# A change to a kernel

A Trainium2 kernel in Tile. Each change is traced through the code before it is run; then its result is given, and at the end why.

## The inputs

From the reference program:

~~~python
D_MODEL = 2048
BATCH = 1
SEQ = 256
DEPTH = 2
N_MIXERS = 4
HEAD_DIM = 128
N_SB_HEADS = D_MODEL // HEAD_DIM
N_FOX_HEADS = D_MODEL // HEAD_DIM
SWA_HEAD_DIM = 64
N_SWA_HEADS = D_MODEL // SWA_HEAD_DIM
N_SWA_KV_HEADS = N_SWA_HEADS // 8
WINDOW = 128
MLA_HEADS = D_MODEL // 128
Q_LORA = D_MODEL // 4
KV_LORA = D_MODEL // 8
QK_NOPE = 128
QK_ROPE = 64
V_HEAD = 128
ROPE_THETA = 10000.0
MEM_LEN = 256
MEM_HEADS = 4
MEM_HEAD_DIM = 128
D_FF = ((8 * D_MODEL // 3 + 255) // 256) * 256
CONV_WIDTH = 3
NUM_BUCKETS = 32
MAX_DISTANCE = 128
Q_BLOCK = 128
EPS = 1e-6
SB_W = N_SB_HEADS * HEAD_DIM
FOX_W = N_FOX_HEADS * HEAD_DIM
SWA_W = N_SWA_HEADS * SWA_HEAD_DIM
SWA_KV_W = N_SWA_KV_HEADS * SWA_HEAD_DIM
MLA_W = MLA_HEADS * V_HEAD
MEM_W = MEM_HEADS * MEM_HEAD_DIM
kernel_name = 'hybrid_interleaved_sb_fox_swa_mla'
~~~

The reference program's inputs, by name, type and shape:

~~~text
x: float32 [1, 256, 2048]
mem: float32 [1, 256, 2048]
positions: int32 [1, 256]
rel_bias: float32 [32, 32]
attn_norm: float32 [2, 2048]
mem_norm: float32 [2, 2048]
w_mem_kv: float32 [2, 2048, 1024]
ffn_norm: float32 [2, 2048]
ffn_w_up: float32 [2, 2048, 11264]
ffn_conv_w: float32 [2, 3, 11264]
ffn_conv_b: float32 [2, 11264]
ffn_w_down: float32 [2, 5632, 2048]
final_norm: float32 [2048]
sb_w_in: float32 [1, 2048, 6656]
sb_w_out: float32 [1, 2560, 2048]
fox_w_in: float32 [1, 2048, 6672]
fox_b_f: float32 [1, 16]
fox_w_out: float32 [1, 2560, 2048]
swa_w_in: float32 [0, 2048, 3072]
swa_sinks: float32 [0, 32]
swa_w_out: float32 [0, 2560, 2048]
mla_w_in: float32 [0, 2048, 1344]
mla_q_norm: float32 [0, 512]
mla_w_uq: float32 [0, 512, 3072]
mla_kv_norm: float32 [0, 256]
mla_w_ukv: float32 [0, 256, 4096]
mla_w_out: float32 [0, 2560, 2048]
~~~

## The kernel

This version passes the check below. Parts that the changes do not touch are left out, as marked.

~~~python
from contextlib import ExitStack
import concourse.bass as bass
import concourse.tile as tile
from concourse import mybir
from concourse._compat import with_exitstack
F32 = mybir.dt.float32
F32R = mybir.dt.float32r
BF16 = mybir.dt.bfloat16
AF = mybir.ActivationFunctionType
ALU = mybir.AluOpType
AX = mybir.AxisListType
P = 128
T = 256
HD = 128
MH = 4
EPS = 1e-6
SCALE = HD ** -0.5
NEG = -1e30
CW = 1024
SPARE = 7
AHEAD = 2
SHIFT = 16
RAW = 7
def thirds(nf):
    a = (nf + 2) // 3
    b = (nf - a + 1) // 2
    return [a, b, nf - a - b]
class Nothing:
    def __getattr__(self, name):
        return self
    def __call__(self, *args, **kwargs):
        return self
    def __getitem__(self, key):
        return self
class Ordered:
    def __init__(self, tc, engine):
        self.tc, self.engine, self.last = tc, engine, None
    def __getattr__(self, name):
        op = getattr(self.engine, name)
        def issue(*args, **kwargs):
            r = op(*args, **kwargs)
            if self.last is not None:
                self.tc.add_manual_dep(r.ins, self.last,
                                       mybir.DependencyInfo(mybir.DependencyClass.NoSync,
                                                            mybir.DependencyReason.DATA), reason="order")
            self.last = r.ins.name
            return r
        return issue
class Late:
    def __init__(self, trunk, items, lo, hi):
        self.trunk, self.items, self.lo, self.hi = trunk, items, lo, hi
    def __len__(self):
        return self.hi - self.lo
    def __iter__(self):
        for i in range(self.lo, self.hi):
            self.trunk.need(self.items, i + 1)
            yield self.items[i]
class Trunk:
    def __init__(self, ctx, tc, a, out, chunks):
        self.a, self.out = a, out
        self.KT = a["xT"].shape[1]
        self.NH = a["wq0"].shape[0]
        self.NF = a["wg0"].shape[0]
        self.chunks, self.moving, self.dry = (*chunks, False) if chunks is not None else ([], set(), True)
        if self.dry:
            no = Nothing()
            self.sp = self.act = self.dve = self.pool = self.pe = no
            self.cp = self.rawp = self.wp = self.padp = self.bigp = self.slots = no
            self.pairp = self.vp = self.sm = self.rp = self.acc = self.zp = self.misc = no
        else:
            nc = tc.nc
            self.sp, self.act, self.dve, self.pool, self.pe = (
                Ordered(tc, e) for e in (nc.sync, nc.scalar, nc.vector, nc.gpsimd, nc.tensor))
            pool = lambda n, b, **k: ctx.enter_context(tc.tile_pool(name=n, bufs=b, **k))
            psum = dict(space=bass.MemoryType.PSUM)
            self.padp = pool("pad", 1)
            self.bigp = pool("big", 1)
            self.wp = pool("w", 1)
            self.slots = pool("slots", MH + max(self.NH, self.KT) + SPARE)
            self.vp = pool("v", 1)
            self.pairp = pool("pair", 3)
            self.rawp = pool("raw", RAW)
            self.cp = pool("const", 1)
            self.sm = pool("small", 2)
            self.rp = pool("rp", 2)
            self.acc = pool("acc", 4, **psum)
# ... lines 87 to 90 left out
        self.chunk = self.loaded = self.copied = 0
        self.raws, self.ws, self.subs = {}, {}, []
    def nm(self, s):
        self.n += 1
        return f"{s}_{self.n}"
    def slot(self, dt=F32R, n=2 * T):
        return self.slots.tile([P, 2 * T], dt, tag="slot", name=self.nm("s"))[:, :n]
    def pair(self, dt=F32):
        return self.pairp.tile([P, 2, 384], dt, tag="pair", name=self.nm("p"))
    def small(self, tag, shape):
        return self.sm.tile(shape, F32, tag=tag, name=self.nm(tag))
    def acc_bank(self):
        return self.acc.tile([P, 2 * T], F32, tag="acc", name=self.nm("acc"))
    def misc_bank(self):
        return self.misc.tile([P, 2 * T], F32, tag="misc", name=self.nm("misc"))
    def pair_bank(self):
        return self.zp.tile([P, 2, 2 * T], F32, tag="zp", name=self.nm("zp"))
    def load(self, name, shape):
        t = self.cp.tile(shape, F32, tag=name, name=name)
        self.act.dma_start(t, self.a[name])
        return t
    def filled(self, name, value, n=P):
        t = self.cp.tile([P, n], F32, tag=name, name=name)
        self.pool.memset(t, value)
        return t
    def triangle(self, name, dt, op, inside, outside, cm, step, blocks=(0,)):
        n = (blocks[-1] + 1) * P
        t = self.slot(F32, n)
        self.pool.memset(t, inside)
        for b in blocks:
            d = t[:, b * P:(b + 1) * P]
            self.pool.affine_select(out=d, in_=d, compare_op=op, fill=outside, base=0, pattern=[[step, P]],
                                    channel_multiplier=cm)
        r = self.cp.tile([P, n], dt, tag=name, name=name)
        self.dve.tensor_copy(r, t)
        return r
    def consts(self):
        self.gains = self.load("gains", [P, 7, self.KT])
        self.mhalf = self.filled("mhalf", -0.5, 2)
        warm = self.small("ms", [P, 2])
        self.act.copy(warm, self.mhalf)
        self.ones = self.filled("ones", 1.0)
        self.ident = self.filled("ident", 0.0)
        self.pool.affine_select(out=self.ident, in_=self.ident, compare_op=ALU.not_equal, fill=1.0, base=0,
                                pattern=[[-1, P]], channel_multiplier=1)
    def late_consts(self):
        cp = self.cp
        self.cw = self.load("convw", [P, 2, 3, 2 * self.NF])
        self.cb = self.load("convb", [P, 2, 2 * self.NF])
        self.bf = self.load("bf", [P, P])
        self.identb = cp.tile([P, P], BF16, tag="identb", name="identb")
        self.dve.tensor_copy(self.identb, self.ident)
        self.negones = cp.tile([P, P], F32R, tag="negones", name="negones")
        self.dve.tensor_scalar(out=self.negones, in0=self.ones, scalar1=-1.0, scalar2=None, op0=ALU.mult)
        yield
        self.negL = self.triangle("negL", F32R, ALU.is_ge, -1.0, 0.0, 1, -1)
        yield
        self.mcausal = self.triangle("mcausal", BF16, ALU.is_ge, 0.0, NEG, 1, -1, (0, 1))
        yield
        self.U = self.triangle("U", F32, ALU.is_ge, 1.0, 0.0, -1, 1)
        self.fsum = cp.tile([P, P], F32, tag="fsum", name="fsum")
        self.pool.memset(self.fsum, 0.0)
        for r in range(0, 6 * self.NH, self.NH):
            for i in range(2):
                d = self.fsum[:, r:r + self.NH]
                self.pool.affine_select(out=d, in_=d, compare_op=ALU.not_equal, fill=1.0, base=-i * self.NH,
                                        pattern=[[-1, self.NH]], channel_multiplier=1)
        yield 3
        heads, self.gate_rows = [], []
        for i, name in enumerate(("queries", "keys")):
            t = cp.tile([P, self.NH], F32, tag=name, name=name)
            self.pool.memset(t, 0.0)
            for b in (0, 32, 64):
                self.pool.affine_select(out=t, in_=t, compare_op=ALU.not_equal, fill=1.0, base=-b - i * self.NH,
                                        pattern=[[-1, self.NH]], channel_multiplier=1)
            heads.append(t)
        yield 2
        for t, name in zip(heads, ("in_queries", "in_keys")):
            r = cp.tile([P, 1], F32, tag=name, name=name)
            self.dve.tensor_reduce(out=r, in_=t, axis=AX.X, op=ALU.add)
            self.gate_rows.append(r)
        self.head_rows = cp.tile([P, self.NH], F32, tag="head_rows", name="head_rows")
        self.dve.tensor_tensor(out=self.head_rows, in0=heads[0], in1=heads[1], op=ALU.add)
    def spawn(self, gen, delay=-1):
        self.bg.append([0, gen])
        if delay < 0:
            self.step(self.bg[-1])
        else:
            self.bg[-1][0] = delay
    def step(self, job):
        try:
            job[0] += next(job[1]) or 0
        except StopIteration:
            self.bg.remove(job)
    def tick(self):
        for job in list(self.bg):
            if job[0] > 0:
                job[0] -= 1
            else:
                self.step(job)
        for sub in self.subs:
            sub()
        self.subs = []
    def need(self, res, n):
        while len(res) < n:
            self.tick()
    def drain(self):
        while self.bg:
            self.tick()
    def load_chunk(self, i, pieces=1):
        src = self.chunks[i]
        n = src.shape[-1]
        raw = self.rawp.tile([P, CW], F32, tag="raw", name=self.nm("raw"))[:, :n]
        for j in range(pieces):
            s = slice(j * n // pieces, (j + 1) * n // pieces)
            self.sp.dma_start(raw[:, s], src[:, s])
        self.raws[i] = raw
    def weight(self, name, i):
        return self.wp.tile([P, CW + (SHIFT if name == "wl" else 0)], F32R, tag=f"{name}{i % (AHEAD + 1)}",
                            name=self.nm(name))
    def shift(self, i):
        return 0 if i in self.moving else SHIFT
    def split_pieces(self, i, pieces):
        raw = self.raws.pop(i)
        n = raw.shape[-1]
        wh, wl = self.weight("wh", i)[:, :n], self.weight("wl", i)[:, self.shift(i):self.shift(i) + n]
        self.ws[i] = (wh, wl)
        for j in range(pieces):
            s = slice(j * n // pieces, (j + 1) * n // pieces)
            self.act.copy(wh[:, s], raw[:, s])
            yield lambda s=s: self.dve.tensor_tensor(out=wl[:, s], in0=raw[:, s], in1=wh[:, s].bitcast(F32),
                                                     op=ALU.subtract)
    def split_chunk(self, i):
        self.subs.extend(self.split_pieces(i, 1))
    def stream(self, src, moving=False):
        if self.dry:
            if moving:
                self.moving.add(len(self.chunks))
            self.chunks.append(src)
            return Nothing(), Nothing()
        i = self.chunk
        self.chunk += 1
        last = len(self.chunks)
        last_load = min(i + AHEAD + RAW, self.loaded + 2, last)
        while self.loaded < last_load:
            self.load_chunk(self.loaded)
            self.loaded += 1
        while self.copied < min(i + AHEAD + 1, last):
            self.split_chunk(self.copied)
            self.copied += 1
        return self.ws.pop(i)
    def mm(self, out, l, r, start=False, stop=False):
        self.pe.matmul(out, l, r, start=start, stop=stop, skip_group_check=True)
    def mm3(self, out, lh, ll, rh, rl, start, stop):
        self.mm(out, lh, rh, start, False)
        self.mm(out, lh, rl, False, False)
        self.mm(out, ll, rh, False, stop)
    def colmm(self, ps, w, c0, acts, start, stop):
        wh, wl = w
        for i, x in enumerate(acts):
            s = slice((c0 + i) * P, (c0 + i + 1) * P)
            last = stop and i == len(acts) - 1
            self.mm(ps, wh[:, s], x, start and i == 0, last)
            self.mm(ps[:, :T], wl[:, s], x[:, :T], False, last)
            if i % 4 == 3 or i == len(acts) - 1:
                self.tick()
    def col_job(self, src, acts):
        per = CW // P
        for c in range(0, len(acts), per):
            part = acts[c:c + per]
            w = self.stream(src[:, c * P:(c + len(part)) * P])
            if c == 0:
                ps = self.acc_bank()
            self.colmm(ps, w, 0, part, c == 0, c + per >= len(acts))
        return ps
    def row_job(self, src, acts, before=None):
        nch = src.shape[0]
        for c in range(nch):
            wh, wl = self.stream(src[c], True)
            if before:
                before(c + 2)
            if c == 0:
                pss = [self.acc_bank() for _ in range(2)]
            for i in range(2):
                x = acts[2 * c + i]
                s = slice(i * 512, (i + 1) * 512)
                first, last = c == i == 0, c == nch - 1 and i == 1
                if before:
                    for j, (at, w) in enumerate(((0, wh), (T, wh), (0, wl))):
                        for b in range(2):
                            self.mm(pss[b], x[:, at + b * P:at + (b + 1) * P], w[:, s], first and j == 0,
                                    last and j == 2)
                else:
                    for b in range(2):
                        self.mm3(pss[b], x[:, b * P:(b + 1) * P], x[:, T + b * P:T + (b + 1) * P],
                                 wh[:, s], wl[:, s], first, last)
                self.tick()
        return pss
    def high(self, dst, src):
        self.act.copy(dst, src)
    def low(self, dst, src, high):
        self.dve.tensor_tensor(out=dst, in0=src, in1=high.bitcast(F32), op=ALU.subtract)
    def gain_high(self, dst, x, g):
        self.act.activation(dst[:, :T], x, AF.Copy, scale=g)
    def gain_low(self, dst, x, g):
        self.dve.scalar_tensor_tensor(out=dst[:, T:], in0=x, scalar=g, in1=dst[:, :T].bitcast(F32),
                                      op0=ALU.mult, op1=ALU.subtract)
    def new_ssq(self):
        return [self.rp.tile([P, T], F32, tag="ssq", name=self.nm("ssq"), bufs=1)]
    def square(self, ssq, x, k):
        sq = ssq[0] if k == 0 else self.slot(F32, T)
        self.act.activation(sq, x, AF.Square)
        return sq
    def add_square(self, ssq, sq, k):
        if k > 0:
            self.pool.tensor_tensor(out=ssq[0], in0=ssq[0], in1=sq, op=ALU.add)
        if k == self.KT - 1:
            ssq.append(None)
    def row_squares(self, name, ssq, lead):
        n = self.KT * P // 512
        part = self.small("part", [P, 2, n])
        pieces = [(b, q) for b in range(2) for q in range(n)]
        raws = []
        for j in range(len(pieces) + lead):
            if j < len(pieces):
                b, q = pieces[j]
                raws.append(self.slot(F32))
                self.sp.dma_start(raws[-1], self.a[name][b][:, q * 512:(q + 1) * 512])
            if j >= lead:
                b, q = pieces[j - lead]
                raw = raws[j - lead]
                self.act.activation(raw, raw, AF.Square, accum_out=part[:, b, q:q + 1])
            if j < len(pieces) + lead - 1:
                yield
        total = self.small("total", [P, 2])
        self.dve.tensor_reduce(out=total, in_=part, axis=AX.X, op=ALU.add)
        ssq.append(total)
    def rnorm(self, ssq, res, scaled=False, rows=False):
        while len(ssq) < (1 if rows else 2):
            yield
        if rows:
            sums = ssq[0]
        else:
            if ssq[1] is None:
                yield 1
            ps = self.misc_bank()
            parts = [sq for sq in ssq if sq is not None]
            for i, sq in enumerate(parts):
                for b in range(2):
                    self.mm(ps[:, b:b + 1], sq[:, b * P:(b + 1) * P], self.ones[:, 0:1], i == b == 0,
                            i == len(parts) - 1)
            yield
            sums = ps[:, 0:2]
        ms = self.small("ms", [P, 2])
        self.dve.tensor_scalar(out=ms, in0=sums, scalar1=1.0 / (self.KT * P), scalar2=EPS,
                               op0=ALU.mult, op1=ALU.add)
        rcol = self.small("rcol", [P, 2])
        self.pool.tensor_tensor(out=rcol, in0=ms, in1=self.mhalf, op=ALU.pow)
        yield
        if res is not None:
            res.append(rcol)
            yield
        self.rB_ps = ps = self.misc_bank()
        for b in range(2):
            self.mm(ps[:, b * P:(b + 1) * P], rcol[:, b:b + 1].to_broadcast([P, P]), self.ident, b == 0, True)
        yield
        rB = self.rp.tile([P, T], F32, tag="rB", name=self.nm("rB"))
        self.act.copy(rB, ps[:, :T])
        got = [rB]
        if scaled:
            rBs = self.rp.tile([P, T], F32, tag="rBs", name=self.nm("rBs"), bufs=1)
            self.dve.tensor_scalar(out=rBs, in0=rB, scalar1=SCALE, scalar2=None, op0=ALU.mult)
            got.append(rBs)
        res.extend(got)
    def halves(self, ps, rB):
        t = self.slot(F32, T)
        self.act.copy(t, ps[:, T:])
        self.dve.tensor_tensor(out=t, in0=ps[:, :T], in1=t, op=ALU.add)
        self.dve.tensor_tensor(out=t, in0=t, in1=rB, op=ALU.mult)
        return t
    def scaled_split(self, dst, ps, res, i):
        while len(res) <= i:
            yield
        t = self.halves(ps, res[i])
        yield
        self.high(dst[:, :T], t)
        yield
        self.low(dst[:, T:], t, dst[:, :T])
    def row_split(self, dst, pss, res):
        while not res:
            yield
        rcol = res[0]
        for b in range(2):
            s = rcol[:, b:b + 1]
            self.act.activation(dst[:, b, 0], pss[b], AF.Copy, scale=s)
            yield
            self.dve.scalar_tensor_tensor(out=dst[:, b, 1], in0=pss[b], scalar=s, in1=dst[:, b, 0].bitcast(F32),
                                          op0=ALU.mult, op1=ALU.subtract)
    def tri_values(self, v, hs, a_h, a_l, os_):
        ps = self.misc_bank()
        for i in range(2):
            q = ps[:, i * T:(i + 1) * T]
            h, l = a_h[:, i], a_l[:, i]
            self.mm3(q, v[:, 0, 0, hs[i]], v[:, 0, 1, hs[i]], h[:, :T], l[:, :T], i == 0, True)
            self.mm3(q[:, P:], v[:, 1, 0, hs[i]], v[:, 1, 1, hs[i]], h[:, T:], l[:, T:], False, True)
        yield from self.outputs(ps, os_)
    def outputs(self, ps, os_):
        yield
        for i, o in enumerate(os_):
            self.high(o[:, :T], ps[:, i * T:(i + 1) * T])
        yield
        for i, o in enumerate(os_):
            self.low(o[:, T:], ps[:, i * T:(i + 1) * T], o[:, :T])
    def strict(self, t):
        for b in (0, 2):
            d = t[:, :, b * P:(b + 1) * P]
            self.pool.affine_select(out=d, in_=d, compare_op=ALU.is_gt, fill=0.0, base=0,
                                    pattern=[[0, 2], [1, P]], channel_multiplier=-1)
    def sb_pair(self, qs, ks, v, hs, os_):
        z = self.pair_bank()
        for i in range(2):
            q, k = qs[i], ks[i]
            self.mm3(z[:, i, :T], k[:, :P], k[:, T:T + P], q[:, :T], q[:, T:], True, True)
            self.mm3(z[:, i, T:384], k[:, P:T], k[:, T + P:], q[:, P:T], q[:, T + P:], False, True)
        zz = z[:, :, :384]
        yield
        sp = self.pair()
        self.act.activation(sp, zz, AF.Abs)
        yield
        self.act.activation(sp, sp, AF.Exp, scale=-1.0)
        yield
        self.act.activation(sp, sp, AF.Ln, bias=1.0)
        yield
        self.dve.scalar_tensor_tensor(out=sp, in0=zz, scalar=0.0, in1=sp, op0=ALU.max, op1=ALU.add)
        yield
        self.strict(sp)
        yield
        sh, sl = self.pair(F32R), self.pair(F32R)
        self.high(sh, sp)
        yield
        self.low(sl, sp, sh)
        yield 1
        for i in range(2):
            for s in (sh[:, i], sl[:, i]):
                self.mm(z[:, i, :384], self.negL, s, stop=True)
                self.mm(z[:, i, P:T], self.negones, s[:, T:], stop=True)
        yield
        w = self.pair()
        self.act.activation(w, zz, AF.Exp)
        yield
        self.strict(w)
# ... lines 442 to 446 left out
        yield
        yield from self.tri_values(v, hs, ah, al, os_)
    def softmax(self, s, w, parts):
        n = len(parts)
        nmx, den, rec = (self.small(t, [P, 4]) for t in ("nmx", "den", "rec"))
        for i, (h, c) in enumerate(parts):
            self.dve.tensor_reduce(out=nmx[:, i:i + 1], in_=s[:, h, c], axis=AX.X, op=ALU.max, negate=True)
        yield
        for i, (h, c) in enumerate(parts):
            self.act.activation(w[h][:, c], s[:, h, c], AF.Exp, bias=nmx[:, i:i + 1], accum_out=den[:, i:i + 1])
        yield
        self.dve.reciprocal(rec[:, :n], den[:, :n])
        for i, (h, c) in enumerate(parts):
            self.dve.tensor_scalar(out=w[h][:, c], in0=w[h][:, c], scalar1=rec[:, i:i + 1], scalar2=None,
                                   op0=ALU.mult)
        yield 1
    def fox_gates(self, xg, res):
        KT, NH = self.KT, self.NH
        n = KT * NH
        raw = self.slot(F32, n).rearrange("p (k h) -> p k h", h=NH)
        self.sp.dma_start(raw, self.a["wf"])
        while len(res) < 3:
            yield
        rcol = res[0]
        W = 2 * NH
        wfs = []
        for k in range(0, KT, 4):
            wf = self.slot()
            parts = wf.rearrange("p (k r a h) -> p k r a h", k=4, a=2, h=NH)
            src = raw[:, k:k + 4].unsqueeze(2).to_broadcast([P, 4, P // W, NH])
# ... lines 477 to 481 left out
        ps = self.misc_bank()
# ... lines 483 to 489 left out
        ps = self.misc_bank()
# ... lines 491 to 508 left out
        ps = self.misc_bank()
# ... lines 510 to 513 left out
        c, rest = self.slot(F32, T), self.slot(F32, T)
        self.act.copy(c, ps[:, :T])
        yield
        hi, mid = self.slot(BF16, T), self.slot(BF16, T)
        c3 = self.slot(BF16, T)
        self.dve.tensor_copy(hi, c)
        self.dve.tensor_tensor(out=rest, in0=c, in1=hi, op=ALU.subtract)
# ... lines 521 to 526 left out
        queries, keys = self.gate_rows
        neg = self.small("neg", [P, 1])
        self.dve.tensor_scalar(out=neg, in0=queries, scalar1=-1.0, scalar2=None, op0=ALU.mult)
        ck, cq = (self.cp.tile([P, T], BF16, tag=n, name=n) for n in ("ck", "cq"))
        self.dve.tensor_scalar(out=ck, in0=c3, scalar1=keys[:, 0:1], scalar2=queries[:, 0:1],
                               op0=ALU.mult, op1=ALU.add)
        self.dve.tensor_scalar(out=cq, in0=c3, scalar1=neg[:, 0:1], scalar2=keys[:, 0:1],
                               op0=ALU.mult, op1=ALU.add)
        self.gates = [ck, cq]
    def fox_pair(self, qs, ks, v, hs, os_, h0):
        while not self.gates:
            yield
        ck, cq = self.gates
        ch = self.slot(BF16).rearrange("p (i q) -> p i q", i=2)
        for i in range(2):
            self.dve.tensor_scalar(out=ch[:, i], in0=cq, scalar1=self.head_rows[:, h0 + i:h0 + i + 1], scalar2=None,
                                   op0=ALU.mult)
        yield
        s = self.pair_bank()
        q0, q1, d = slice(0, P), slice(P, T), slice(T, 384)
        for i in range(2):
            q, k, z = qs[i], ks[i], s[:, i]
            self.mm3(z[:, :T], q[:, q1], q[:, T + P:], k[:, :T], k[:, T:], True, True)
            self.mm3(z[:, d], q[:, q0], q[:, T:T + P], k[:, q0], k[:, T:T + P], False, True)
            self.mm(z[:, :T], ch[:, i, q1], ck, stop=True)
            self.mm(z[:, d], ch[:, i, q0], ck[:, q0], stop=True)
            self.mm(z[:, P:384], self.identb, self.mcausal, stop=True)
        yield
        w = self.pair()
        yield from self.softmax(s, [w[:, i] for i in range(2)],
                                [(i, c) for i in range(2) for c in (slice(0, T), d)])
        pt = self.pair_bank()
# ... lines 559 to 566 left out
        yield
        yield from self.tri_values(v, hs, ph, pl, os_)
    def mem_pair(self, qs, h0, os_):
        s = self.pair_bank()
        for i in range(2):
            q, k = qs[i], self.memk[h0 + i]
            for b in range(2):
                self.mm3(s[:, i, b * T:(b + 1) * T], q[:, b * P:(b + 1) * P], q[:, T + b * P:T + (b + 1) * P],
                         k[:, :T], k[:, T:], b == 0, True)
        yield
        w = [self.slot(F32) for _ in range(2)]
        yield from self.softmax(s, w, [(i, slice(b * T, (b + 1) * T)) for i in range(2) for b in range(2)])
        pt = self.pair_bank()
        for i in range(2):
# ... lines 581 to 584 left out
        yield
        ph, pl = [self.slot() for _ in range(2)], [self.slot() for _ in range(2)]
        for i in range(2):
            self.high(ph[i], pt[:, i])
# ... lines 589 to 591 left out
        yield
        ps = self.misc_bank()
        for i in range(2):
            hs = slice((h0 + i) * HD, (h0 + i + 1) * HD)
            for m in range(2):
                mt = slice(m * T, (m + 1) * T)
                self.mm3(ps[:, i * T:(i + 1) * T], self.memv[:, m, 0, hs], self.memv[:, m, 1, hs],
                         ph[i][:, mt], pl[i][:, mt], i == m == 0, m == 1)
        yield from self.outputs(ps, os_)
    def then(self, gen, done, items):
        yield from gen
        done.extend(items)
    def mem_load(self, l, xm):
        KT = self.KT
        raws = {}
        for k in range(0, KT + 4, 2):
            if k < KT:
                raws[k] = self.slot(F32)
                self.sp.dma_start(raws[k], self.a["memT"][:, k:k + 2, :].rearrange("p a t -> p (a t)"))
            if k < 4:
                yield 3
                continue
            for j in range(2):
                m = k - 4 + j
                src = raws[k - 4][:, j * T:(j + 1) * T]
                g = self.gains[:, 2 + l, m:m + 1]
                t = self.slot()
                self.gain_high(t, src, g)
                yield
                self.gain_low(t, src, g)
                xm.append(t)
            if l == 0:
                yield
    def mem_norm(self, ssq):
        res = []
        yield from self.rnorm(ssq, res, rows=True)
        self.mrcol = self.cp.tile([P, 2], F32, tag="mrcol", name="mrcol")
        self.mrB = self.cp.tile([P, T], F32, tag="mrB", name="mrB")
        yield
        self.dve.tensor_copy(self.mrcol, res[0])
        self.dve.tensor_copy(self.mrB, res[1])
        self.mres.extend([self.mrcol, self.mrB])
    def mem_kv(self, l, xm):
        a = self.a
        self.need(xm, self.KT)
        self.memk = []
        for h in range(MH):
            ps = self.col_job(a[f"wmk{l}"][h], xm)
            t = self.bigp.tile([P, 2 * T], F32R, tag=f"memk{h}", name=self.nm("memk"))
            self.spawn(self.scaled_split(t, ps, self.mres, 1))
            self.memk.append(t)
        pss = self.row_job(a[f"wmv{l}"], xm)
        self.memv = self.bigp.tile([P, 2, 2, 512], F32R, tag="memv", name=self.nm("memv"))
        self.spawn(self.row_split(self.memv, pss, self.mres))
    def mixer(self, l, ssq, before=None):
        a, xg = self.a, self.xg
        os_, om, xm, res = [], [], [], []
        self.spawn(self.rnorm(ssq, res, True, rows=bool(before)), 15 if before else 2)
        if before:
            self.spawn(self.row_squares("xR", ssq, 6), 1)
            mssq = []
            self.spawn(self.row_squares("memR", mssq, 6), 10)
            self.spawn(self.mem_norm(mssq), 26)
        self.spawn(self.mem_load(l, xm), 12 if before else 3)
        if l == 1:
            self.spawn(self.fox_gates(xg, res), 0)
        for g in range(self.NH // 4):
            pss = self.row_job(a[f"wv{l}"][g], xg, before if g == 0 else None)
            if before and g == 0:
                self.spawn(self.late_consts())
            v = self.vp.tile([P, 2, 2, 512], F32R, tag="v", name=self.nm("v"))
            self.spawn(self.row_split(v, pss, res))
            for p in range(2):
                qs, ks, hs, oo = [], [], [], []
                for i in range(2):
                    h = 4 * g + 2 * p + i
                    for name, dst, r in (("wq", qs, 2), ("wk", ks, 1)):
                        ps = self.col_job(a[f"{name}{l}"][h], xg)
                        dst.append(self.slot())
                        self.spawn(self.scaled_split(dst[-1], ps, res, r))
                    hs.append(slice((2 * p + i) * HD, (2 * p + i + 1) * HD))
                    oo.append(self.slot())
                os_.extend(oo)
                if l == 0:
                    self.spawn(self.sb_pair(qs, ks, v, hs, oo), 2)
                else:
                    self.spawn(self.fox_pair(qs, ks, v, hs, oo, 4 * g + 2 * p), 1)
            if g == 0:
                self.mem_kv(l, xm)
        for p in range(MH // 2):
            qs, oo = [], []
            for i in range(2):
                ps = self.col_job(a[f"wqm{l}"][2 * p + i], xg)
                qs.append(self.slot())
                self.spawn(self.scaled_split(qs[-1], ps, res, 2))
                oo.append(self.slot())
            self.spawn(self.then(self.mem_pair(qs, 2 * p, oo), om, oo), 4 if p else 5)
        return os_, om
    def project(self, parts, done):
        for n0 in range(0, self.KT, 4):
            pss = []
            for i, (src, per, acts) in enumerate(parts):
                last = i == len(parts) - 1
                for j in range(0, 4, per):
                    w = self.stream(src(n0 + j))
                    for m in range(per):
                        if i == 0:
                            pss.append(self.acc_bank())
                        self.colmm(pss[j + m], w, m * len(acts), acts, i == 0, last)
                        if last:
                            self.spawn(self.add_to_x(n0 + j + m, pss[j + m], done))
    def add_to_x(self, n, ps, done):
        x = self.x[:, n]
        for half in (ps[:, T:], ps[:, :T]):
            self.dve.tensor_tensor(out=x, in0=half, in1=x, op=ALU.add)
        if done:
            yield
            yield from done(n)
    def next_norm(self, g):
        ssq = self.new_ssq()
        def done(n):
            x, gain = self.x[:, n], self.gains[:, g, n:n + 1]
            self.gain_high(self.xg[n], x, gain)
            sq = self.square(ssq, x, n)
            yield
            self.gain_low(self.xg[n], x, gain)
            self.add_square(ssq, sq, n)
        return ssq, done
    def to_rows(self):
        n = self.KT * P // 512
        self.xr = [pool.tile([P, n, 512], F32, tag=tag, name=f"xr{tag}")
                   for pool, tag in ((self.bigp, "memv"), (self.vp, "v"))]
        self.gain_rows = []
        for g in range(n):
            t = self.bigp.tile([P, 512], F32, tag=f"memk{g}", name=f"gr{g}")
            self.sp.dma_start(t, self.a["gainR"][:, g * 512:(g + 1) * 512])
            self.gain_rows.append(t)
        for k in range(0, self.KT, 2):
            ps = self.misc_bank()
            for b in range(2):
                for j in range(2):
# ... lines 733 to 735 left out
            for b in range(2):
                self.act.copy(self.xr[b][:, k // 4, k % 4 * P:(k % 4 + 2) * P], ps[:, b * T:(b + 1) * T])
            yield 1
    def project_rows(self, src, n, hid, lo, last):
# ... lines 740 to 742 left out
        for g in range(ng):
            pss = None
            held = AHEAD + 1 if last and g == ng - 1 else 1
            for c0 in [*range(nch - held), nch - held]:
                ws = []
                for c in range(c0, nch if c0 == nch - held else c0 + 1):
                    w = self.stream(src[g][:, c * CW:min((c + 1) * CW, n * 512)], True)
                    ws.extend((w, c, i) for i in range(min(2, n - 2 * c)))
                if pss is None:
                    pss = [self.acc_bank() for _ in range(2)]
                steps = [((b,), t) for b in range(2) for t in ws] if len(ws) > 2 else [((0, 1), t) for t in ws]
                for bs, ((wh, wl), c, i) in steps:
                    self.need(hid, lo + 2 * c + i + 1)
                    x, s = hid[lo + 2 * c + i], slice(i * 512, (i + 1) * 512)
                    end = 2 * c + i == n - 1
                    for b in bs:
                        self.mm3(pss[b], x[:, b * P:(b + 1) * P], x[:, T + b * P:T + (b + 1) * P],
                                 wh[:, s], wl[:, s], c == i == 0, end)
                    if len(bs) > 1 or i:
                        self.tick()
                    if end:
                        for b in bs:
                            self.spawn(self.add_to_rows(b, g, pss[b], last))
    def add_to_rows(self, b, g, ps, last):
        x = self.xr[b][:, g]
        self.dve.tensor_tensor(out=x, in0=ps, in1=x, op=ALU.add)
        if not last:
            return
        if g < 3:
            yield
        self.act.activation(self.slot(F32), x, AF.Square, accum_out=self.parts[b][:, g:g + 1])
# ... lines 774 to 779 left out
    def final_start(self):
        n = self.KT * P // 512
        self.y = self.x.rearrange("p (b k) t -> p b (k t)", b=2)
        self.parts = [self.small(f"part{b}", [P, n]) for b in range(2)]
    def finish(self, b):
        total, ms, r = (self.small(f"{t}{b}", [P, 1]) for t in ("total", "ms", "r"))
        self.dve.tensor_reduce(out=total, in_=self.parts[b], axis=AX.X, op=ALU.add)
        self.dve.tensor_scalar(out=ms, in0=total, scalar1=1.0 / (self.KT * P), scalar2=EPS, op0=ALU.mult, op1=ALU.add)
        self.pool.tensor_tensor(out=r, in0=ms, in1=self.mhalf[:, 0:1], op=ALU.pow)
        for g, dma in ((2, self.act), (0, self.sp), (1, self.act), (3, self.sp)):
            y = self.y[:, b, g * 512:(g + 1) * 512]
            if g == 2:
                self.act.activation(y, y, AF.Copy, scale=r)
            else:
                self.dve.tensor_scalar(out=y, in0=y, scalar1=r, scalar2=None, op0=ALU.mult)
            dma.dma_start(self.out[b][:, g * 512:(g + 1) * 512], y)
# ... lines 796 to 809 left out
    def gate(self, ps, rn, l, j, out):
        s = yield from self.conv(ps, rn, l, j)
        self.act.activation(s, s, AF.Silu)
        out.append(s)
    def value(self, ps, rn, l, j, gate, hid):
        c = yield from self.conv(ps, rn, l, self.NF + j)
        while not gate:
            yield
        self.dve.tensor_tensor(out=c, in0=c, in1=gate[0], op=ALU.mult)
        yield
        h = self.slot()
        self.high(h[:, :T], c)
        yield
        self.low(h[:, T:], c, h[:, :T])
        hid.append(h)
    def ffn(self, l, ssq):
        a = self.a
        rn, hid = [], []
# ... lines 828 to 850 left out
    def start(self):
        KT = self.KT
        def fetch(p):
            if 2 * p < KT:
                self.sp.dma_start(self.x[:, 2 * p:2 * p + 2], self.a["xT"][:, 2 * p:2 * p + 2])
        def prepare(p, piece=None):
            for k in (2 * p, 2 * p + 1) if 2 * p < KT else ():
                x, g = self.x[:, k], self.gains[:, 0, k:k + 1]
                self.gain_high(self.xg[k], x, g)
                low = next(piece) if piece else None
                self.gain_low(self.xg[k], x, g)
                if piece:
                    low()
# ... lines 864 to 873 left out
    def place(self):
        self.blank(self.padp, "pad", 1920)
        for i in range(AHEAD + 1):
            for name in ("wh", "wl"):
                t = self.weight(name, i)
                if not self.dry:
                    self.pool.memset(t[:, :1].bitcast(F32), 0.0)
            self.blank(self.wp, f"gap{i}", 512 - 4 * SHIFT)
    def blank(self, pool, tag, size):
        if not self.dry:
            t = pool.tile([P, size // 4], F32, tag=tag, name=tag)
            self.pool.memset(t[:, :1], 0.0)
    def run(self):
        KT = self.KT
        self.place()
        xg = self.bigp.tile([P, KT, 2 * T], F32R, tag="xg", name="xg")
        self.x = self.bigp.tile([P, KT, T], F32, tag="x", name="x")
# ... lines 891 to 893 left out
        ssq, before = self.start()
# ... lines 895 to 907 left out
def trunk_kernel(ctx, tc, arrays, out):
    order = Trunk(ctx, tc, arrays, out, None)
    order.run()
    Trunk(ctx, tc, arrays, out, (order.chunks, order.moving)).run()
def pack(i):
    import numpy as np
    f = {k: np.asarray(v) for k, v in i.items()}
    D = f["x"].shape[-1]
    KT = D // P
    NH = D // HD
    FF = f["ffn_w_down"].shape[1]
    NF = FF // P
    MW = MH * HD
    def cols(w):
        K, N = w.shape
        return np.ascontiguousarray(w.reshape(K // P, P, N // P, P).transpose(2, 1, 0, 3)).reshape(N // P, P, K)
    def rows(w):
        K, N = w.shape
        t = w.reshape(K // (2 * P), 2, P, N // 512, 512).transpose(3, 0, 2, 1, 4)
        return np.ascontiguousarray(t).reshape(N // 512, K // (2 * P), P, 1024)
    def act(x):
        return np.ascontiguousarray(x[0].T.reshape(KT, P, T).transpose(1, 0, 2))
    def vec(g):
        return g.reshape(g.shape[:-1] + (-1, P))
# ... lines 932 to 939 left out
    bf = np.zeros((P, P), np.float32)
# ... lines 941 to 967 left out
def kernel(**inputs):
# ... lines 969 to 973 left out
    aps = {k: nc.dram_tensor(f"in_{k}", v.shape, mybir.dt.from_np(v.dtype), kind="ExternalInput").ap()
           for k, v in arrays.items()}
    shape = (2, P, arrays["gainR"].shape[1])
    out = nc.dram_tensor("out_y", shape, F32, kind="ExternalOutput").ap()
# ... lines 978 to 983 left out
~~~

## The check

Each version is built for the chip and then run in the instruction-level simulator with its race detector on. The run must end, and the outputs must be finite and agree with the reference within bounds. A version can fail by a data race, a semaphore race, a deadlock, NaN or inf, wrong values, a read of memory that it has not written, or a refusal by the build. The simulator fills memory that was never written with NaN and refuses most reads of bytes that still belong to an earlier tile. Tile gives a tile its slot at its first write; tiles of one tag take their slots in the order in which the code first writes them, while other ready work may be reordered; a deadlock over slots is found when the kernel is built.

## Change 1, to the kernel above

~~~diff
--- before.py
+++ after.py
@@ -121,9 +121,10 @@
             d = t[:, b * P:(b + 1) * P]
             self.pool.affine_select(out=d, in_=d, compare_op=op, fill=outside, base=0, pattern=[[step, P]],
                                     channel_multiplier=cm)
+        yield 1
         r = self.cp.tile([P, n], dt, tag=name, name=name)
         self.dve.tensor_copy(r, t)
-        return r
+        setattr(self, name, r)
     def consts(self):
         self.gains = self.load("gains", [P, 7, self.KT])
         self.mhalf = self.filled("mhalf", -0.5, 2)
@@ -135,19 +136,17 @@
                                 pattern=[[-1, P]], channel_multiplier=1)
     def late_consts(self):
         cp = self.cp
-        self.cw = self.load("convw", [P, 2, 3, 2 * self.NF])
-        self.cb = self.load("convb", [P, 2, 2 * self.NF])
-        self.bf = self.load("bf", [P, P])
         self.identb = cp.tile([P, P], BF16, tag="identb", name="identb")
         self.dve.tensor_copy(self.identb, self.ident)
         self.negones = cp.tile([P, P], F32R, tag="negones", name="negones")
         self.dve.tensor_scalar(out=self.negones, in0=self.ones, scalar1=-1.0, scalar2=None, op0=ALU.mult)
         yield
-        self.negL = self.triangle("negL", F32R, ALU.is_ge, -1.0, 0.0, 1, -1)
-        yield
-        self.mcausal = self.triangle("mcausal", BF16, ALU.is_ge, 0.0, NEG, 1, -1, (0, 1))
-        yield
-        self.U = self.triangle("U", F32, ALU.is_ge, 1.0, 0.0, -1, 1)
+        yield from self.triangle("negL", F32R, ALU.is_ge, -1.0, 0.0, 1, -1)
+        yield
+        yield from self.triangle("mcausal", BF16, ALU.is_ge, 0.0, NEG, 1, -1, (0, 1))
+        yield
+        yield from self.triangle("U", F32, ALU.is_ge, 1.0, 0.0, -1, 1)
+        yield
         self.fsum = cp.tile([P, P], F32, tag="fsum", name="fsum")
         self.pool.memset(self.fsum, 0.0)
         for r in range(0, 6 * self.NH, self.NH):
@@ -171,6 +170,10 @@
             self.gate_rows.append(r)
         self.head_rows = cp.tile([P, self.NH], F32, tag="head_rows", name="head_rows")
         self.dve.tensor_tensor(out=self.head_rows, in0=heads[0], in1=heads[1], op=ALU.add)
+        yield 20
+        self.bf = self.load("bf", [P, P])
+        self.cw = self.load("convw", [P, 2, 3, 2 * self.NF])
+        self.cb = self.load("convb", [P, 2, 2 * self.NF])
     def spawn(self, gen, delay=-1):
         self.bg.append([0, gen])
         if delay < 0:
@@ -306,62 +309,54 @@
             self.pool.tensor_tensor(out=ssq[0], in0=ssq[0], in1=sq, op=ALU.add)
         if k == self.KT - 1:
             ssq.append(None)
-    def row_squares(self, name, ssq, lead):
+    def row_norm(self, name, out, lead):
         n = self.KT * P // 512
         part = self.small("part", [P, 2, n])
-        pieces = [(b, q) for b in range(2) for q in range(n)]
-        raws = []
-        for j in range(len(pieces) + lead):
-            if j < len(pieces):
-                b, q = pieces[j]
-                raws.append(self.slot(F32))
-                self.sp.dma_start(raws[-1], self.a[name][b][:, q * 512:(q + 1) * 512])
+        raws = [self.slot(F32) for q in range(2 * n)]
+        for j in range(2 * n + lead):
+            if j < 2 * n:
+                self.sp.dma_start(raws[j], self.a[name][j // n][:, j % n * 512:(j % n + 1) * 512])
             if j >= lead:
-                b, q = pieces[j - lead]
-                raw = raws[j - lead]
-                self.act.activation(raw, raw, AF.Square, accum_out=part[:, b, q:q + 1])
-            if j < len(pieces) + lead - 1:
+                i = j - lead
+                self.act.activation(raws[i], raws[i], AF.Square, accum_out=part[:, i // n, i % n:i % n + 1])
+            yield
+        total, ms, rcol = (self.small(t, [P, 2]) for t in ("total", "ms", "rcol"))
+        self.dve.tensor_reduce(out=total, in_=part, axis=AX.X, op=ALU.add)
+        self.dve.tensor_scalar(out=ms, in0=total, scalar1=1.0 / (self.KT * P), scalar2=EPS, op0=ALU.mult, op1=ALU.add)
+        self.pool.tensor_tensor(out=rcol, in0=ms, in1=self.mhalf, op=ALU.pow)
+        yield 1
+        out.append(rcol)
+    def rnorm(self, ssq, res, scaled=False, rcol=None):
+        if rcol is None:
+            while len(ssq) < 2:
                 yield
-        total = self.small("total", [P, 2])
-        self.dve.tensor_reduce(out=total, in_=part, axis=AX.X, op=ALU.add)
-        ssq.append(total)
-    def rnorm(self, ssq, res, scaled=False, rows=False):
-        while len(ssq) < (1 if rows else 2):
-            yield
-        if rows:
-            sums = ssq[0]
-        else:
-            if ssq[1] is None:
-                yield 1
+            yield 1
             ps = self.misc_bank()
-            parts = [sq for sq in ssq if sq is not None]
-            for i, sq in enumerate(parts):
-                for b in range(2):
-                    self.mm(ps[:, b:b + 1], sq[:, b * P:(b + 1) * P], self.ones[:, 0:1], i == b == 0,
-                            i == len(parts) - 1)
-            yield
-            sums = ps[:, 0:2]
-        ms = self.small("ms", [P, 2])
-        self.dve.tensor_scalar(out=ms, in0=sums, scalar1=1.0 / (self.KT * P), scalar2=EPS,
-                               op0=ALU.mult, op1=ALU.add)
-        rcol = self.small("rcol", [P, 2])
-        self.pool.tensor_tensor(out=rcol, in0=ms, in1=self.mhalf, op=ALU.pow)
-        yield
-        if res is not None:
-            res.append(rcol)
-            yield
-        self.rB_ps = ps = self.misc_bank()
+            for b in range(2):
+                self.mm(ps[:, b:b + 1], ssq[0][:, b * P:(b + 1) * P], self.ones[:, 0:1], b == 0, True)
+            yield
+            ms = self.small("ms", [P, 2])
+            self.dve.tensor_scalar(out=ms, in0=ps[:, 0:2], scalar1=1.0 / (self.KT * P), scalar2=EPS,
+                                   op0=ALU.mult, op1=ALU.add)
+            rcol = [self.small("rcol", [P, 2])]
+            self.pool.tensor_tensor(out=rcol[0], in0=ms, in1=self.mhalf, op=ALU.pow)
+            yield
+        while not rcol:
+            yield
+        rcol = rcol[0]
+        res.append(rcol)
+        yield
+        ps = self.misc_bank()
         for b in range(2):
             self.mm(ps[:, b * P:(b + 1) * P], rcol[:, b:b + 1].to_broadcast([P, P]), self.ident, b == 0, True)
         yield
         rB = self.rp.tile([P, T], F32, tag="rB", name=self.nm("rB"))
         self.act.copy(rB, ps[:, :T])
-        got = [rB]
+        res.append(rB)
         if scaled:
             rBs = self.rp.tile([P, T], F32, tag="rBs", name=self.nm("rBs"), bufs=1)
             self.dve.tensor_scalar(out=rBs, in0=rB, scalar1=SCALE, scalar2=None, op0=ALU.mult)
-            got.append(rBs)
-        res.extend(got)
+            res.append(rBs)
     def halves(self, ps, rB):
         t = self.slot(F32, T)
         self.act.copy(t, ps[:, T:])
@@ -622,9 +617,9 @@
                 xm.append(t)
             if l == 0:
                 yield
-    def mem_norm(self, ssq):
+    def mem_norm(self, rcol):
         res = []
-        yield from self.rnorm(ssq, res, rows=True)
+        yield from self.rnorm(None, res, False, rcol)
         self.mrcol = self.cp.tile([P, 2], F32, tag="mrcol", name="mrcol")
         self.mrB = self.cp.tile([P, T], F32, tag="mrB", name="mrB")
         yield
@@ -646,19 +641,20 @@
     def mixer(self, l, ssq, before=None):
         a, xg = self.a, self.xg
         os_, om, xm, res = [], [], [], []
-        self.spawn(self.rnorm(ssq, res, True, rows=bool(before)), 15 if before else 2)
         if before:
-            self.spawn(self.row_squares("xR", ssq, 6), 1)
-            mssq = []
-            self.spawn(self.row_squares("memR", mssq, 6), 10)
-            self.spawn(self.mem_norm(mssq), 26)
+            xcol, mcol = [], []
+            self.spawn(self.rnorm(None, res, True, xcol), 15)
+            self.spawn(self.row_norm("xR", xcol, 8), 0)
+            self.spawn(self.row_norm("memR", mcol, 13), 18)
+            self.spawn(self.mem_norm(mcol), 30)
+            self.spawn(self.late_consts(), 3)
+        else:
+            self.spawn(self.rnorm(ssq, res, True), 2)
         self.spawn(self.mem_load(l, xm), 12 if before else 3)
         if l == 1:
             self.spawn(self.fox_gates(xg, res), 0)
         for g in range(self.NH // 4):
             pss = self.row_job(a[f"wv{l}"][g], xg, before if g == 0 else None)
-            if before and g == 0:
-                self.spawn(self.late_consts())
             v = self.vp.tile([P, 2, 2, 512], F32R, tag="v", name=self.nm("v"))
             self.spawn(self.row_split(v, pss, res))
             for p in range(2):
~~~

### Trace

1. The diff, in order.
 - `triangle` becomes a generator: `yield 1` now sits between the Pool writes of `t` (tag "slot") and the DVE copy into `cp` tile `r`, and `setattr(self, name, r)` replaces the return.
 - `late_consts`: three `yield from self.triangle(...)`, an extra `yield` after U, and the loads of `bf`, `cw`, `cb` moved to the end behind `yield 20`.
 - `row_squares` becomes `row_norm`: the same loads and squares, with `total`, `ms`, `rcol` (pool "small", 2 bufs) computed inside and `rcol` appended to a list.
 - `rnorm`: `rows` is replaced by `rcol`; `self.rB_ps` and the several-part sum go; `res` is filled one element at a time.
 - `mem_norm` takes the list.
 - `mixer`: new spawns and delays; `late_consts` now starts with delay 3 instead of after the first row job.

2. Tick arithmetic. `spawn` with delay d takes its first step on tick d+1. The first `row_job` has 2048/256 = 8 chunks and ticks twice each, so ticks 1 to 16. Each `col_job` has 16 acts and ticks four times. Four per `p` give 16 ticks, so `mem_kv` is reached after tick 48.

3. `late_consts`, first step tick 4: `identb` and `negones`, from `ident` and `ones`. Are those written by then? `consts` writes them together with `gains`, and `prepare` inside `start` reads `self.gains`, before `mixer` runs. They exist.
 Tick 5 writes the `negL` slot, tick 6 counts down, tick 7 copies and sets `self.negL`. `mcausal` takes 8 and 10, U 11 and 13. `fsum` is at 14, `heads` at 18, `gate_rows` and `head_rows` at 21.
 After `yield 20`, tick 42 loads `bf`, `cw`, `cb`. The first reader of `negL` is `sb_pair`, spawned after tick 32 with delay 2, so its first step is tick 35. Readers of `mcausal`, `U`, `head_rows` and the gate rows belong to layer 1. The bodies using `cw`, `cb`, `bf` (`conv`, `fox_gates`) are partly left out, but they run in the FFN and in layer 1, after layer 0's mixer of well over a hundred ticks. The setattr names equal the attributes read (`self.negL`, `self.mcausal`). No read precedes its write.

4. `row_norm("xR", xcol, 8)`: n = 16*128/512 = 4, so eight raws. j = 0 loads on tick 1, j = 7 on tick 8. j = 8 squares i = 0 on tick 9 into `part[:, 0, 0:1]`; j = 12 squares i = 4 into `part[:, 1, 0:1]`; j = 15 squares i = 7 into `part[:, 1, 3:4]` on tick 16. All eight columns are written before the reduce on tick 17. `yield 1` passes tick 18, and tick 19 appends.
 Each raw is loaded before it is squared. `memR`, lead 13, delay 18: loads ticks 19 to 26, squares 32 to 39, reduce 40, append 42.

5. Is `rcol` complete for its readers? Its spawn with delay 15 waits in `while not rcol`. It precedes `row_norm` in `bg`, so it sees the list on tick 20 and appends `rcol` to `res`. Tick 21 issues the two matmuls into a misc bank, b = 0 with start. Tick 22 copies `rB` and makes `rBs`. The pow that writes `rcol` was issued on tick 17, so Tile orders every reader after it. In the other branch `rcol = [self.small(...)]` makes `rcol[0]` the tile, and the matmul pair has start on b = 0 only. The Trainium skill says a `first_mm` clears the bank's bits and a later matmul to a clear column overwrites, so column 1 is right.

6. Does anything depend on the old list form of `ssq` or on `res` being filled in one go? `new_ssq` returns one tile and `add_square` appends one None, so the former parts list had one element in this branch. `scaled_split` waits on `len(res) <= i`, `row_split` on `not res`, `fox_gates` on three; all accept a gradual fill. `res` could not be None before, since `res.extend(got)` followed. No printed line reads `rB_ps`; hidden lines are not judged.

7. PSUM acc banks (4): can the later `res` jam them? The first row job holds two until `row_split`. That job is after the rnorm job in `bg`, so it issues b = 0's high on tick 20 and the last low on tick 22. `q0` takes the third bank before tick 17's work, `k0` the fourth after tick 20. `q1` asks for a fifth after tick 24, by when the first two and `q0` (halves on tick 22) have been read in code order. Each bank's last reader precedes the next allocation that needs it. No cycle.

8. Slots: 4 + 16 + 7 = 27. Does the longer lead (8 raws held to tick 32) overfill them? The eager `[self.slot(F32) for q in range(2 * n)]` claims nothing, as a slot is taken at first write.
 Ticks 1 to 13: at most 8 xR raws plus one triangle tile, and one `memT` raw from 13.
 `mem_load` first steps on tick 13 (k = 0), 17 (k = 2), 21 (k = 4), then every third tick, each making two `xm` tiles; k = 18 starts on tick 42 and the last low is on 44.
 Tick 31: 8 memR + 3 memT + 8 xm + q0, k0, q1 = 22.
 Tick 33: 6 + 3 + 9 + 4 + one `halves` tile = 23. Tick 34: 5 + 3 + 10 + 4 + 1 = 23.
 Tick 35: `sb_pair` reads qs and ks for the last time, so four go free.
 Tick 39: memR holds none. The peak stays below 27, so the code order itself is always executable, and engine orders follow it. After tick 39 the change adds no slot tile.

9. `need(xm, 16)` after tick 48: sixteen are appended by tick 44. `mem_norm` steps from 31, sees `mcol` on 42, matmuls on 43, `rB` on 44, copies on 45 and extends `mres`. The `scaled_split` of `memk` waits on `mres` in any case. No endless loop.

10. Small pool, two buffers each: `part`, `total`, `ms`, `rcol` are taken once by xR and once by memR in this mixer. The xR `rcol` lives through layer 0's `row_split`s, memR's dies at the tick-45 copy. The next `rcol`, after the mixer, finds a free buffer. `rB` (2) is the same: x's and memory's, the latter freed on 45.

11. Operand legality: Pool `pow` works on SBUF tiles only. `tensor_scalar` reads PSUM on VectorE only, with one tensor input. `bf`, `cw`, `cb` are plain DMAs from ACT. Triangle copies stay on VectorE from SBUF. No new Pool access to PSUM. The dry pass uses `Nothing` for tiles, and `row_norm` and `triangle` index only those; the stream order comes from the mixer's own jobs, so both passes agree.

12. Weighing: no fault survives. The riskiest new access is the set of memR raws held together with `xm`, closed by the peak of 23 against `MH + max(self.NH, self.KT) + SPARE` = 27. Next is the late load of `cw`, `cb`, `bf` on tick 42, closed by the length of the mixer before the FFN. What is left is the unseen lines. The forecast is a pass.

Verdict before the run: it passes the check (chance of passing: 91 in 100).

### Result

The version passed the check.

## Why change 1 passed

A near version deadlocked:

~~~text
DeadlockException: Deadlock detected!
Tile row_97_612 (needed by I-633, InstDMACopy from kernel.py::41) is waiting for a slot of tag 'memv' of pool 'big' (bufs=1); all of that tag's slots are held by row_96_611.
If the tiles on a line above must be live at the same time, raise bufs= for their tag or give some of them another tag.
  line 975, in kernel: with tile.TileContext(nc) as tc:
~~~

From that version to this one:

~~~diff
--- before.py
+++ after.py
@@ -313,6 +313,5 @@
         n = self.KT * P // 512
         part = self.small("part", [P, 2, n])
-        raws = [self.bigp.tile([P, n, 512], F32, tag="memv", name=self.nm("row"))[:, q] for q in range(n)]
-        raws += [self.bigp.tile([P, 512], F32, tag=f"memk{q}", name=self.nm("row")) for q in range(n)]
+        raws = [self.slot(F32) for q in range(2 * n)]
         for j in range(2 * n + lead):
             if j < 2 * n:
@@ -647,6 +646,6 @@
             self.spawn(self.rnorm(None, res, True, xcol), 15)
             self.spawn(self.row_norm("xR", xcol, 8), 0)
-            self.spawn(self.row_norm("memR", mcol, 13), 24)
-            self.spawn(self.mem_norm(mcol), 36)
+            self.spawn(self.row_norm("memR", mcol, 13), 18)
+            self.spawn(self.mem_norm(mcol), 30)
             self.spawn(self.late_consts(), 3)
         else:
~~~

`row_norm` issues eight loads, j = 0 to 7, before its first Square: at j = 8 for xR (lead 8) and at j = 13 for memR (lead 13). In code order all eight raw tiles are therefore live together, and with a slot each no load has to wait for a Square of the same call. `raws = [self.slot(F32) for q in range(2 * n)]` provides that: tag "slot" has `MH + max(self.NH, self.KT) + SPARE` = 27 buffers, and a tile claims one only at its first write.

The near version built its first four raws with `self.bigp.tile([P, n, 512], F32, tag="memv", ...)[:, q]` inside the comprehension. That makes four whole tiles, not four slices of one, and pool "big" has bufs=1. The message names the result: `row_97_612` waits for the 'memv' slot held by `row_96_611`, and I-633, an `InstDMACopy`, needs it. The held tile's last reader is its Square, which the code issues only after the other loads of the same call. The exact cycle is not printed; likely it closes through the `Ordered` chains, ACT work ahead of that Square needing SP loads queued behind I-633.

The rule comes from the message and the code: raws that must be live together cannot exceed their tag's buffers. The message does not say whether the pair belongs to xR or memR.

On a chip. No chip run of this version is shown, and a pass in the simulator leaves that open.

The trace in hindsight. The forecast was right. Step 8 decided it: 4 + 16 + 7 = 27 slots, and its counts recompute to 22 on tick 31 and 23 on ticks 33 and 34. Its check that code order never needs more slots than exist is exactly what the near version violates.

Step 11 is false in "index only those": `row_norm` also indexes `self.a[name][j // n]`, a real DRAM array in the dry pass, which is harmless.

The ticks of steps 2 to 5, 7 and 9 recompute. Step 8 did not count slots past tick 39; the run settles that they suffice. Step 3 leaned on `conv` and `fox_gates`, partly left out, for the readers of `cw`, `cb`, `bf`; the pass settles that doubt for the simulator.

To carry over. When a loop loads several tiles before it consumes the first, count the tiles live together against `bufs` of their tag, and check whether an indexed `tile()` call inside a comprehension makes one tile or one per trip.
